# A change to a kernel

A Trainium2 kernel in Tile for eight cores. Each change is traced through the code before it is run; then its result is given, and at the end why.

## The inputs

From the reference program:

~~~python
D_MODEL = 2048
BATCH = 1
SEQ = 256
DEPTH = 2
N_MIXERS = 2
HEAD_DIM = 128
EPS = 1e-6
FOX_HEADS = D_MODEL // HEAD_DIM
FOX_BLOCK = 128
DIL_PATTERNS = ((128, 1), (512, 4), (2048, 16))
N_GROUPS = len(DIL_PATTERNS)
DIL_SPAN = 128
DIL_HEADS = D_MODEL // (2 * HEAD_DIM)
DIL_V_DIM = D_MODEL // DIL_HEADS
ALIBI_MAX_EXP = 8.0
D_FF = 4 * D_MODEL
N_FOX_LAYERS = (DEPTH + 1) // 2
N_DIL_LAYERS = DEPTH // 2
kernel_name = "fox_dilated_hybrid_trunk"
_drawn_inputs = setup_float32
def setup_float32(seed: int = 0) -> dict:
    key = jax.random.key(0)
    ks = jax.random.split(key, 16)
    D = D_MODEL
    nrm = lambda k, shape, fan_in: jax.random.normal(k, shape, jnp.float32) * fan_in ** -0.5
    x = jax.random.normal(ks[0], (BATCH, SEQ, D), jnp.float32)
    fox_qkv = nrm(ks[1], (N_FOX_LAYERS, D, 3 * FOX_HEADS * HEAD_DIM), D)
    fox_fg = 0.1 * nrm(ks[2], (N_FOX_LAYERS, D, FOX_HEADS), D)
    fox_w_in = jnp.concatenate([fox_qkv, fox_fg], axis=-1)
    fox_b_f = 3.0 + 0.1 * jax.random.normal(ks[3], (N_FOX_LAYERS, FOX_HEADS), jnp.float32)
    fox_q_gain = 1.0 + 0.02 * jax.random.normal(ks[4], (N_FOX_LAYERS, HEAD_DIM), jnp.float32)
    fox_k_gain = 1.0 + 0.02 * jax.random.normal(ks[5], (N_FOX_LAYERS, HEAD_DIM), jnp.float32)
    fox_w_out = nrm(ks[6], (N_FOX_LAYERS, FOX_HEADS * HEAD_DIM, D), FOX_HEADS * HEAD_DIM)
    dil_cols = 2 * N_GROUPS * DIL_HEADS * HEAD_DIM + DIL_HEADS * DIL_V_DIM
    dil_w_in = nrm(ks[7], (N_DIL_LAYERS, D, dil_cols), D)
    dil_q_gain = 1.0 + 0.02 * jax.random.normal(ks[8], (N_DIL_LAYERS, N_GROUPS, HEAD_DIM), jnp.float32)
    dil_k_gain = 1.0 + 0.02 * jax.random.normal(ks[9], (N_DIL_LAYERS, N_GROUPS, HEAD_DIM), jnp.float32)
    dil_w_out = nrm(ks[10], (N_DIL_LAYERS, DIL_HEADS * DIL_V_DIM, D), DIL_HEADS * DIL_V_DIM)
    mix_norm_g = 1.0 + 0.02 * jax.random.normal(ks[11], (DEPTH, D), jnp.float32)
    mlp_norm_g = 1.0 + 0.02 * jax.random.normal(ks[12], (DEPTH, D), jnp.float32)
    mlp_w_up = nrm(ks[13], (DEPTH, D, D_FF), D)
    mlp_w_down = nrm(ks[14], (DEPTH, D_FF, D), D_FF)
    return {"x": x, "fox_w_in": fox_w_in, "fox_b_f": fox_b_f, "fox_q_gain": fox_q_gain,
            "fox_k_gain": fox_k_gain, "fox_w_out": fox_w_out, "dil_w_in": dil_w_in,
            "dil_q_gain": dil_q_gain, "dil_k_gain": dil_k_gain, "dil_w_out": dil_w_out,
            "mix_norm_g": mix_norm_g, "mlp_norm_g": mlp_norm_g,
            "mlp_w_up": mlp_w_up, "mlp_w_down": mlp_w_down}
def setup_float32(seed=0):
    import zlib
    import numpy as np
    out = dict(_drawn_inputs(seed))
    spreads = {}
    factors = {'fox_b_f': 23.272,
     'fox_q_gain': 8.0,
     'fox_k_gain': 8.0,
     'dil_q_gain': 8.0,
     'dil_k_gain': 8.0,
     'mix_norm_g': 4.687}
    for name, (base, spread) in spreads.items():
        noise = np.random.default_rng([zlib.crc32(name.encode()), seed]).standard_normal(out[name].shape)
        drawn = base * np.exp(spread * noise) if base else spread * noise
        out[name] = __import__('jax').numpy.asarray(drawn.astype(out[name].dtype))
    for name, factor in factors.items():
        out[name] = (out[name] * factor).astype(out[name].dtype)
    return out
def setup_inputs():
    return {k: jnp.asarray(v).astype(jnp.bfloat16) for k, v in setup_float32(0).items()}
~~~

## The kernel

This version passes the check below.

~~~python
import ml_dtypes
import numpy as np
import concourse.bass as bass
from concourse import mybir
BF = mybir.dt.bfloat16
FH = mybir.dt.float16
F32 = mybir.dt.float32
ACT = mybir.ActivationFunctionType
ALU = mybir.AluOpType
G8 = [list(range(8))]
EPS = 1e-6
D = 2048
T = 128
PSUM = bass.MemoryType.PSUM
AXES = ("core_a", "core_b", "hbm")
def input_shard_spec():
    return {
        "fox_w_out": (None, None, AXES),
        "dil_w_out": (None, None, AXES),
        "mlp_w_up": (None, None, AXES),
        "mlp_w_down": (None, AXES, None),
        "mlp_norm_g": (None, AXES),
    }
def _dil_bias():
    i = np.arange(128)[:, None] + 128
    j = np.arange(256)[None, :]
    dist = i - j
    n = 24
    slopes = np.exp2(-8.0 * np.arange(1, n + 1, dtype=np.float32) / n).astype(np.float32).reshape(3, 8)
    tab = np.zeros((8, 128, 3, 256), np.float32)
    for g, r in enumerate((1, 4, 16)):
        ok = (dist >= 0) & (dist % r == 0) & (dist <= 128 * r)
        for h in range(8):
            tab[h, :, g, :] = np.where(ok, -slopes[g, h] * dist.astype(np.float32), np.float32(-1e30))
    return tab
def kernel(tc, ins, outs):
    nc = tc.nc
    out = outs[0]
    PACE = 4
    dep = mybir.DependencyInfo(mybir.DependencyClass.Sync, mybir.DependencyReason.DATA)
    bias_dram = nc.inline_tensor(_dil_bias().reshape(8 * 128, 768), "dil_bias_tab")
    bf = ml_dtypes.bfloat16
    eye = np.eye(128, dtype=np.float32)
    tri = (np.arange(128)[:, None] <= np.arange(128)[None, :]).astype(np.float32)
    cm = np.where(np.arange(256)[None, :] <= np.arange(128)[:, None] + 128, 0.0, -1e30).astype(np.float32)
    id_dram = nc.inline_tensor(eye.astype(bf), "const_id")
    cdram = nc.inline_tensor(np.concatenate([tri, np.ones((128, 128), np.float32), cm], axis=1).astype(bf), "const_tab")
    nc.scalar.preload_act_table_set("natural_log_exp_and_others")
    with (
        tc.tile_pool(name="cst", bufs=1) as cp,
        tc.tile_pool(name="wts", bufs=11) as wp,
        tc.tile_pool(name="buf", bufs=1) as bp,
        tc.tile_pool(name="tmp", bufs=2) as tp,
        tc.tile_pool(name="tm1", bufs=1) as t1p,
        tc.tile_pool(name="acc", bufs=4, space=PSUM) as pacc,
        tc.tile_pool(name="pS", bufs=1, space=PSUM) as pS,
        tc.tile_pool(name="psm", bufs=2, space=PSUM) as psm,
    ):
        pid = nc.sync.partition_id()
        wdmas = []
        pace = [4]
        def wdma(o, i):
            d = nc.sync.dma_start(o, i)
            p = pace[0]
            if len(wdmas) >= p:
                tc.add_manual_dep(d.ins, wdmas[-p].ins.name, dep, reason="pace")
            wdmas.append(d)
        xin = ins["x"][0]
        xt = []
        for h in range(2):
            t = bp.tile([128, D], BF, name=f"xt{h}")
            xt.append(t)
        idbf = cp.tile([128, 128], BF, name="idbf")
        prw = cp.tile([32, 128], BF, name="prw")
        bft = cp.tile([128, 2], BF, name="bft")
        cst = cp.tile([128, 512], BF, name="cst")
        nc.vector.memset(prw[:], 0.0)
        for q in range(2):
            nc.sync.dma_start(xt[0][:, q * 1024:q * 1024 + 1024], xin[0:128, q * 1024:q * 1024 + 1024])
        mg = ins["mix_norm_g"]
        nc.scalar.dma_start(idbf[:], id_dram[:, :])
        nc.scalar.dma_start(prw[0:16, :], mg[0, :].rearrange("(t p) -> t p", p=128))
        u1 = cst[:, 0:256]
        cmbf = cst[:, 256:512]
        def chunk():
            return wp.tile([128, 4128], BF, name="wch")
        w1 = ins["fox_w_in"][0].rearrange("(t p) c -> p t c", p=128)
        wq = chunk()
        wk = chunk()
        wv = chunk()
        wq1 = wq[:, 0:4096].rearrange("p (t c) -> p t c", t=16)
        wk1 = wk[:, 0:4096].rearrange("p (t c) -> p t c", t=16)
        wv1 = wv[:, :].rearrange("p (t c) -> p t c", t=16)
        for kk in range(0, 16, 4):
            wdma(wq1[:, kk:kk + 4, :], w1[:, kk:kk + 4, bass.ds(pid * 256, 256)])
            wdma(wk1[:, kk:kk + 4, :], w1[:, kk:kk + 4, bass.ds(pid * 256 + 2048, 256)])
            if kk == 4:
                nc.sync.dma_start(xt[1][:], xin[128:256, :])
        for l in range(2):
            c0 = 16 if l == 0 else 20
            nc.sync.dma_start(prw[c0:c0 + 2, :], ins["mlp_norm_g"][l, :].rearrange("(t p) -> t p", p=128))
        nc.sync.dma_start(prw[22:23, :], ins["fox_q_gain"][0:1, :])
        nc.sync.dma_start(prw[23:24, :], ins["fox_k_gain"][0:1, :])
        nc.sync.dma_start(prw[24:27, :], ins["dil_q_gain"][0])
        nc.sync.dma_start(prw[27:30, :], ins["dil_k_gain"][0])
        nc.sync.dma_start(prw[18:20, :], mg[1, bass.ds(pid * 256, 256)].rearrange("(t p) -> t p", p=128))
        nc.sync.dma_start(bft[:], ins["fox_b_f"][0:1, bass.ds(pid * 2, 2)].to_broadcast([128, 2]))
        nc.sync.dma_start(cst[:], cdram[:, :])
        for kk in range(0, 16, 4):
            wdma(wv1[:, kk:kk + 4, 0:256], w1[:, kk:kk + 4, bass.ds(pid * 256 + 4096, 256)])
            if kk == 4:
                nc.sync.dma_start(wv1[:, :, 256:258], w1[:, :, bass.ds(pid * 2 + 6144, 2)])
        xo = bp.tile([128, 2, 256], BF, name="xo")
        nc.sync.dma_start(xo[:], xin.rearrange("(h t) c -> t h c", t=128)[:, :, bass.ds(pid * 256, 256)])
        dbias = cp.tile([128, 3, 256], F32, name="dbias")
        def load_sq(src):
            c = chunk()
            v = c[:, 0:4096].rearrange("p (t c) -> p t c", t=16)
            s = src.rearrange("(t p) c -> p t c", p=128)
            for kk in range(0, 16, 2):
                wdma(v[:, kk:kk + 2, :], s[:, kk:kk + 2, :])
            return v
        def load_down(src, gidx):
            c = chunk()
            v = c[:, 0:4096].rearrange("p (t c) -> p t c", t=8)
            s = src.rearrange("(t p) c -> p t c", p=128)
            for kk in range(0, 8):
                wdma(v[:, kk:kk + 1, :], s[:, kk:kk + 1, gidx * 512:gidx * 512 + 512])
            return v
        W = {}
        def load_layer_rest(l):
            W["out", l] = load_sq(ins["fox_w_out" if l == 0 else "dil_w_out"][0])
            W["up", l] = [load_sq(ins["mlp_w_up"][l][:, g * 256:g * 256 + 256]) for g in range(4)]
            W["down", l] = [load_down(ins["mlp_w_down"][l], g) for g in range(4)]
        load_layer_rest(0)
        nc.sync.dma_start(dbias[:].rearrange("p g k -> p (g k)"), bias_dram[bass.ds(pid * 128, 128), :])
        w2 = ins["dil_w_in"][0].rearrange("(t p) c -> p t c", p=128)
        dtiles = []
        for pair in ((0, 1), (2, 3), (4, 5)):
            c = chunk()
            v = c[:, 0:4096].rearrange("p (u t c) -> p u t c", u=2, t=16)
            for u, ci in enumerate(pair):
                base = (ci % 3) * 1024 + (ci // 3) * 3072
                for kk in range(0, 16, 4):
                    wdma(v[:, u, kk:kk + 4, :], w2[:, kk:kk + 4, bass.ds(pid * 128 + base, 128)])
                dtiles.append(v[:, u])
        c = chunk()
        wv2 = c[:, 0:4096].rearrange("p (t c) -> p t c", t=16)
        for kk in range(0, 16, 4):
            for k2 in (kk, kk + 2):
                wdma(wv2[:, k2:k2 + 2, :], w2[:, k2:k2 + 2, bass.ds(pid * 256 + 6144, 256)])
        load_layer_rest(1)
        idfh = cp.tile([128, 128], FH, name="idfh")
        idf = cp.tile([128, 128], F32, name="idf")
        ones_bf = cp.tile([128, 128], BF, name="ones_bf")
        eps_bf = cp.tile([128, 128], BF, name="eps_bf")
        ones_f = cp.tile([128, 128], F32, name="ones_f")
        ones_q = cp.tile([128, 128], FH, name="ones_q")
        epst = cp.tile([128, 1], F32, name="epst")
        onet = cp.tile([128, 1], F32, name="onet")
        nc.vector.memset(ones_bf[:], 1.0)
        nc.vector.memset(epst[:], EPS)
        nc.vector.memset(onet[:], 1.0)
        nc.vector.memset(eps_bf[:], EPS / 128)
        nc.vector.memset(ones_f[:], 1.0)
        nc.vector.memset(ones_q[:], 0.125)
        pf = cp.tile([128, 32], F32, name="pf")
        bff = cp.tile([128, 2], F32, name="bff")
        sc = T ** -0.5
        nc.vector.tensor_copy(idfh[:], idbf[:])
        nc.vector.tensor_copy(idf[:], idbf[:])
        def xb(name, dt=BF):
            return bp.tile([128, 8, 256], dt, name=name)
        R = {}
        ST = {}
        hhi, hlo = {}, {}
        for h in range(2):
            hhi[h] = bp.tile([128, 16, 128], FH, name=f"hhi{h}")
            hlo[h] = bp.tile([128, 16, 128], FH, name=f"hlo{h}")
            ro = xb(f"ro{h}", FH)
            rx = xb(f"rx{h}")
            as8 = lambda t: t[:].rearrange("p (j r) f -> p j r f", j=2)
            for l in range(2):
                R["o", l, h] = ro[:]
                R["x", l, h] = rx[:]
                R["p", l, h] = as8(hlo[h]).bitcast(BF)
                R["y", l, h] = as8(hhi[h]) if l == 0 else as8(hhi[h]).bitcast(BF)
                ST["x", l, h] = bp.tile([128, 128], F32, name=f"sx{l}{h}")
                nc.vector.memset(ST["x", l, h][:], 0.0)
        for h in range(2):
            ST["y", 0, h] = bp.tile([128, 128], F32, name=f"sy{h}")
            nc.vector.memset(ST["y", 0, h][:], 0.0)
        shared = [t for t in R.values()] + [t[:] for t in ST.values()]
        keys = []
        for k in R:
            keys += [k + (0,), k + (1,)] if k[0] in "py" else [k]
        keys += [("s",) + k for k in ST]
        res = bp.tile([128, 2, 256], F32, name="res")
        khi = bp.tile([128, 2, 256], FH, name="khi")
        klo = bp.tile([128, 2, 256], FH, name="klo")
        vt1 = [bp.tile([128, 256], FH, name=f"vt1{h}") for h in range(2)]
        nlf = [bp.tile([128, 2, 2], BF, name=f"nlf{h}") for h in range(2)]
        k2t = bp.tile([128, 3, 256], FH, name="k2t")
        vt2 = [bp.tile([128, 256], FH, name=f"vt2{h}") for h in range(2)]
        with tc.collective(replica_groups=G8, shared_outs=shared, sems=len(keys)) as cc:
            sem = dict(zip(keys, cc.sems))
            def bcast(key, dst, src, acq, **kw):
                inc = cc.remote_dma_broadcast_einops(dst, src, remote_sem=sem[key], **kw)
                cc.wait_inc(sem[key], inc, acquire=[acq])
            def gather(key, src):
                bcast(key, R[key], src, R[key], repeat="R p f -> S p R f")
            def gather_piece(key, j, src):
                bcast(key + (j,), R[key][:, j], src, R[key][:, j], repeat="R p f -> S p R f")
            def a2a_piece(key, j, src):
                bcast(key + (j,), R[key][:, j], src, R[key][:, j], rearrange="R p S f -> S p R f")
            def gather_stat(key, src):
                bcast(("s",) + key, ST[key][0:8, :], src, ST[key][:], repeat="R p t -> S (R p) t")
            ev = {}
            clock = [0.0]
            def fire(key):
                ev[key] = clock[0]
            def run_tasks(tasks):
                live = [[g, 0.0, None] for g in tasks]
                while live:
                    pick, soon = None, None
                    for t in live:
                        if t[2] is not None:
                            if t[2][0] not in ev:
                                continue
                            t[1] = ev[t[2][0]] + t[2][1]
                            t[2] = None
                        if t[1] <= clock[0]:
                            pick = t
                            break
                        if soon is None or t[1] < soon:
                            soon = t[1]
                    if pick is None:
                        assert soon is not None, "no task can run"
                        clock[0] = soon
                        continue
                    try:
                        y = next(pick[0])
                    except StopIteration:
                        live.remove(pick)
                        continue
                    if isinstance(y, tuple):
                        if y[0] == "need":
                            pick[2] = (y[1], y[2])
                        elif y[0] == "w":
                            pick[1] = clock[0] + y[1]
                        else:
                            pick[1] = y[1]
                    else:
                        clock[0] += y
                        pick[1] = clock[0]
            M = 66.0
            cc_, ediag = {}, {}
            def warm():
                ps = psm.tile([128, 128], F32, name="sm")
                for i in range(54):
                    nc.tensor.matmul(ps[:], ones_bf[:], ones_bf[:], start=True, stop=True)
                yield ("until", 5800.0)
            def params():
                yield ("until", 13500.0)
                ps = psm.tile([128, 32], BF, name="sm")
                nc.tensor.transpose(ps[:], prw[:], idbf[0:32, 0:32])
                yield 60.0
                nc.vector.tensor_copy(pf[:, 16:32], ps[:, 16:32])
                nc.vector.tensor_copy(bff[:], bft[:])
                nc.vector.tensor_tensor(pf[:, 22:23], pf[:, 22:23], pf[:, 23:24], ALU.mult)
                nc.vector.tensor_scalar(pf[:, 22:23], pf[:, 22:23], sc, None, ALU.mult)
                nc.vector.tensor_scalar(pf[:, 24:27], pf[:, 24:27], sc, None, ALU.mult)
            def prep(h):
                yield ("until", 3700.0 if h == 0 else 9900.0)
                if h == 0:
                    pg = psm.tile([128, 16], BF, name="sm")
                    nc.tensor.transpose(pg[:], prw[0:16, :], idbf[0:16, 0:16])
                sq = t1p.tile([128, 1024], BF, name="sqj")
                sq1 = t1p.tile([128, 512], BF, name="sql")
                sq2 = t1p.tile([128, 512], BF, name="sqk")
                s2 = tp.tile([128, 3], F32, name="s2")
                nc.scalar.activation(sq[:], xt[h][:, 0:1024], ACT.Square, accum_out=s2[:, 0:1])
                nc.scalar.activation(sq1[:], xt[h][:, 1024:1536], ACT.Square, accum_out=s2[:, 1:2])
                nc.vector.tensor_tensor_reduce(
                    out=sq2[:], in0=xt[h][:, 1536:2048], in1=xt[h][:, 1536:2048], scale=1.0, scalar=0.0,
                    op0=ALU.mult, op1=ALU.add, accum_out=s2[:, 2:3])
                st = tp.tile([128, 8], F32, name="st")
                nc.vector.scalar_tensor_tensor(st[:, 0:1], s2[:, 0:1], s2[:, 1:2], s2[:, 2:3], ALU.add, ALU.add)
                nc.scalar.activation(st[:, 1:2], st[:, 0:1], ACT.Ln, bias=epst[:], scale=1.0 / D)
                sb = tp.tile([128, 1], BF, name="sb")
                nc.scalar.activation(sb[:], st[:, 1:2], ACT.Exp, scale=-0.5)
                dg = tp.tile([128, 128], BF, name="dg")
                nc.vector.tensor_scalar(dg[:], idbf[:], sb[:], None, ALU.mult)
                nc.scalar.activation(st[:, 2:3], st[:, 1:2], ACT.Exp, scale=-0.5)
                if h == 0:
                    nc.vector.tensor_copy(pf[:, 0:16], pg[:])
                yield ("w", 2000.0)
                hi, lo = hhi[h], hlo[h]
                for b in range(4):
                    ps = pacc.tile([128, 4, 128], F32, name="acc")
                    for i in range(4):
                        t = b * 4 + i
                        nc.tensor.matmul(ps[:, i, :], xt[h][:, t * 128:t * 128 + 128], dg[:], start=True, stop=True)
                        nc.scalar.activation(hi[:, t, :], ps[:, i, :], ACT.Copy, scale=pf[:, t:t + 1])
                        nc.vector.scalar_tensor_tensor(lo[:, t, :], ps[:, i, :], pf[:, t:t + 1], hi[:, t, :], ALU.mult, ALU.subtract)
                    yield 4 * M
                    if b == 0:
                        fire(("prep", h))
                    yield ("w", 750.0)
                cv = bp.tile([128, 1], F32, name=f"cv{h}")
                nc.vector.reciprocal(st[:, 3:4], sb[:])
                nc.vector.tensor_tensor(cv[:], st[:, 2:3], st[:, 3:4], ALU.mult)
                nc.vector.reciprocal(st[:, 4:5], cv[:])
                nc.vector.tensor_scalar(st[:, 5:6], st[:, 4:5], st[:, 4:5], EPS, ALU.mult, ALU.mult)
                ed = bp.tile([128, 128], BF, name=f"ed{h}")
                nc.vector.tensor_scalar(ed[:], idbf[:], st[:, 5:6], None, ALU.mult)
                cc_[h], ediag[h] = cv, ed
                fire(("prepend", h))
            QK, QKV2 = {}, {}
            def qk1(h):
                yield ("need", ("prep", h), 400.0)
                ps = pacc.tile([128, 4, 128], F32, name="acc")
                QK[h] = ps
                n = 0
                for k in range(16):
                    for c in range(4):
                        w = (wq1 if c < 2 else wk1)[:, k, (c % 2) * 128:(c % 2) * 128 + 128]
                        for src in (hhi[h], hlo[h]):
                            nc.tensor.matmul(ps[:, c, :], w, src[:, k, :], start=(n == 0), stop=(n == 127), skip_group_check=True)
                            n += 1
                    yield 8 * M
                    if h == 0 and k % 4 == 3:
                        yield ("until", 8600.0 + 800.0 * (k // 4))
                fire(("qk", h))
            def v1(h):
                yield ("until", 16000.0)
                yield ("need", ("prepend", h), 0.0)
                ps = pacc.tile([128, 512], F32, name="acc")
                for k in range(16):
                    nc.tensor.matmul(ps[:, 0:258], hhi[h][:, k, :], wv1[:, k, :], start=(k == 0), stop=(k == 15))
                    if k % 4 == 3:
                        yield 8 * M
                nc.vector.tensor_scalar(vt1[h][:], ps[:, 0:256], cc_[h][:], None, ALU.mult)
                y = tp.tile([128, 6, 2], F32, name="ly")
                nc.vector.scalar_tensor_tensor(y[:, 0, :], ps[:, 256:258], cc_[h][:], bff[:], ALU.mult, ALU.add)
                nc.vector.scalar_tensor_tensor(y[:, 1, :], y[:, 0, :], -1.0, y[:, 0, :], ALU.mult, ALU.max)
                nc.scalar.activation(y[:, 2, :], y[:, 1, :], ACT.Exp, scale=-1.0)
                nc.scalar.activation(y[:, 3, :], y[:, 2, :], ACT.Ln, bias=onet[:])
                nc.vector.tensor_scalar(y[:, 4, :], y[:, 0, :], -1.0, 0.0, ALU.mult, ALU.max)
                nc.vector.tensor_tensor(y[:, 5, :], y[:, 4, :], y[:, 3, :], ALU.add)
                nc.vector.tensor_copy(nlf[h][:, 0, :], y[:, 5, :])
                nc.vector.tensor_tensor(nlf[h][:, 1, :], y[:, 5, :], nlf[h][:, 0, :], ALU.subtract)
                fire(("v", h))
            rk1 = bp.tile([128, 2, 256], F32, name="rk1")
            def att1(h):
                yield ("need", ("qk", h), 150.0)
                ps = QK[h]
                ts = slice(h * 128, h * 128 + 128)
                nk = 128 * (h + 1)
                sq = t1p.tile([128, 4, 128], FH, name="hsqa")
                nc.scalar.activation(sq[:], ps[:], ACT.Square, scale=0.25)
                qhi = tp.tile([128, 2, 128], FH, name="qhi")
                qlo = tp.tile([128, 2, 128], FH, name="qlo")
                nc.vector.tensor_copy(khi[:, :, ts], ps[:, 2:4, :])
                nc.scalar.activation(qhi[:], ps[:, 0:2, :], ACT.Copy, scale=pf[:, 22:23])
                nc.vector.tensor_tensor(klo[:, :, ts], ps[:, 2:4, :], khi[:, :, ts], ALU.subtract)
                nc.vector.scalar_tensor_tensor(qlo[:], ps[:, 0:2, :], pf[:, 22:23], qhi[:], ALU.mult, ALU.subtract)
                yield ("w", 700.0)
                nr = psm.tile([128, 258], F32, name="sm")
                nc.tensor.matmul(nr[:, 0:256], ones_q[:], sq[:, 2:4, :], start=True, stop=False, skip_group_check=True)
                nc.tensor.matmul(nr[:, 0:256], ones_bf[:], ediag[h][:].unsqueeze(1).to_broadcast([128, 2, 128]), start=False, stop=False, skip_group_check=True)
                for j in range(2):
                    nc.tensor.matmul(nr[:, 256 + j:257 + j], sq[:, j, :], ones_q[:, 0:1], start=False, stop=False, skip_group_check=True)
                nc.tensor.matmul(nr[:, 256:258], ediag[h][:], ones_bf[:, 0:2], start=False, stop=True, skip_group_check=True)
                yield 6 * M
                lr = t1p.tile([128, 258], F32, name="lr")
                rq = tp.tile([128, 2], F32, name="rqc")
                nc.scalar.activation(lr[:], nr[:], ACT.Ln)
                nc.scalar.activation(rk1[:, :, ts], lr[:, 0:256].rearrange("p (a b) -> p a b", a=2), ACT.Exp, scale=-0.5)
                nc.scalar.activation(rq[:], lr[:, 256:258], ACT.Exp, scale=-0.5)
                yield ("w", 350.0)
                SC = pS.tile([128, 2, 2, 256], F32, name="S")
                S, C = SC[:, 0], SC[:, 1]
                for j in range(2):
                    o_ = S[:, j, 0:nk]
                    nc.tensor.matmul(o_, qhi[:, j, :], khi[:, j, 0:nk], start=(j == 0), stop=False, skip_group_check=True)
                    nc.tensor.matmul(o_, qlo[:, j, :], khi[:, j, 0:nk], start=False, stop=False, skip_group_check=True)
                    nc.tensor.matmul(o_, qhi[:, j, :], klo[:, j, 0:nk], start=False, stop=(j == 1), skip_group_check=True)
                yield 6 * M * (h + 1)
                yield ("need", ("v", h), 1200.0)
                nc.tensor.matmul(C[:, :, 0:nk], idbf[:], cmbf[:, 256 - nk:256].unsqueeze(1).to_broadcast([128, 2, nk]), start=True, stop=False, skip_group_check=True)
                for hh in range(h + 1):
                    for j in range(2):
                        for pc in range(2):
                            nc.tensor.matmul(C[:, j, hh * 128:nk], nlf[hh][:, pc, j:j + 1].to_broadcast([128, 128]), u1[:, 0:nk - hh * 128],
                                             start=False, stop=(hh == h and pc == 1 and j == 1), skip_group_check=True)
                yield 6 * M if h == 0 else 16 * M
                ot = tp.tile([128, 2, 128], FH, name="ot1")
                sn = t1p.tile([128, 2, nk], F32, name="sna")
                mn = tp.tile([128, 8], F32, name="mna")
                P = t1p.tile([128, 2, nk], FH, name="Pa")
                dg = tp.tile([128, 2, 128], FH, name="dgsa")
                for j in range(2):
                    nc.vector.scalar_tensor_tensor(sn[:, j, :], S[:, j, 0:nk], rq[:, j:j + 1], rk1[:, j, 0:nk], ALU.mult, ALU.mult)
                    nc.vector.tensor_tensor_reduce(out=sn[:, j, :], in0=sn[:, j, :], in1=C[:, j, 0:nk], scale=-1.0, scalar=3.0e38,
                                                   op0=ALU.add, op1=ALU.min, accum_out=mn[:, j:j + 1])
                    nc.scalar.activation(P[:, j, :], sn[:, j, :], ACT.Exp, bias=mn[:, j:j + 1], scale=-1.0, accum_out=mn[:, 2 + j:3 + j])
                for j in range(2):
                    nc.vector.reciprocal(mn[:, 4 + j:5 + j], mn[:, 2 + j:3 + j])
                    nc.vector.tensor_scalar(dg[:, j, :], idfh[:], mn[:, 4 + j:5 + j], None, ALU.mult)
                yield ("w", 1700.0 if h == 0 else 2400.0)
                pt = psm.tile([128, 2, h + 1, 128], F32, name="sm")
                PT = t1p.tile([128, 2, h + 1, 128], FH, name="PTa")
                for j in range(2):
                    for kb in range(h + 1):
                        nc.tensor.matmul(pt[:, j, kb, :], P[:, j, kb * 128:kb * 128 + 128], dg[:, j, :], start=True, stop=True)
                nc.scalar.activation(PT[:, 0], pt[:, 0], ACT.Copy)
                nc.vector.tensor_copy(PT[:, 1], pt[:, 1])
                yield 2 * M * (h + 1)
                yield ("w", 500.0)
                ops = psm.tile([128, 2, 128], F32, name="sm")
                for j in range(2):
                    for kb in range(h + 1):
                        nc.tensor.matmul(ops[:, j, :], vt1[kb][:, j * 128:j * 128 + 128], PT[:, j, kb, :], start=(kb == 0), stop=(kb == h))
                yield 2 * M * (h + 1)
                nc.vector.tensor_copy(ot[:], ops[:])
                gather(("o", 0, h), ot[:].rearrange("p a b -> p (a b)"))
                yield ("w", 400.0)
                fire(("o", 0, h))
            def own_res():
                yield ("until", 18000.0)
                for h in range(2):
                    ps = psm.tile([128, 2, 128], BF, name="sm")
                    for j in range(2):
                        nc.tensor.transpose(ps[:, j, :], xo[:, h, j * 128:j * 128 + 128], idbf[:])
                    nc.vector.tensor_copy(res[:, :, h * 128:h * 128 + 128], ps[:])
                    yield 2 * M
                fire("res")
            def send_stat(key, sq):
                ps = psm.tile([128, 128], F32, name="sm")
                for j in range(2):
                    nc.tensor.matmul(ps[:], ones_bf[:], sq[:, j, :], start=(j == 0), stop=(j == 1))
                row = tp.tile([1, 128], F32, name="srow")
                nc.scalar.activation(row[:], ps[0:1, :], ACT.Copy)
                gather_stat(key, row[:])
            def outp(l, h):
                yield ("need", ("o", l, h), XL)
                if l == 0:
                    yield ("need", "res", 0.0)
                w = W["out", l]
                r = R["o", l, h]
                ps = pacc.tile([128, 2, 128], F32, name="acc")
                for c in range(2):
                    for k in range(16):
                        nc.tensor.matmul(ps[:, c, :], w[:, k, c * 128:c * 128 + 128],
                                         r[:, k // 2, (k % 2) * 128:(k % 2) * 128 + 128], start=(k == 0), stop=(k == 15))
                        if k % 8 == 7:
                            yield 8 * M
                rs = res[:, :, h * 128:h * 128 + 128]
                nc.vector.tensor_tensor(rs, rs, ps[:], ALU.add)
                xs = tp.tile([128, 2, 128], BF, name="xs")
                c0 = 16 if l == 0 else 20
                nc.vector.tensor_tensor(xs[:], rs, pf[:, c0:c0 + 2].unsqueeze(2).to_broadcast([128, 2, 128]), ALU.mult)
                gather(("x", l, h), xs[:].rearrange("p a b -> p (a b)"))
                sq = tp.tile([128, 2, 128], BF, name="ssq")
                nc.scalar.activation(sq[:], rs, ACT.Square)
                yield ("w", 700.0)
                fire(("x", l, h))
                send_stat(("x", l, h), sq)
                yield 2 * M
            r1, aT, resT = {}, {}, {}
            def rstat(l, h):
                ps = psm.tile([128, 128], F32, name="sm")
                nc.tensor.matmul(ps[:], ones_f[:], ST["x", l, h][:], start=True, stop=True)
                r = bp.tile([128, 128], F32, name=f"r1{l}{h}")
                nc.scalar.activation(r[:], ps[:], ACT.Ln, bias=epst[:], scale=1.0 / D)
                nc.scalar.activation(r[:], r[:], ACT.Exp, scale=-0.5)
                r1[l, h] = r
            def res_t(h):
                yield ("need", ("x", 1, h), 0.0)
                ps = psm.tile([128, 2, 128], F32, name="sm")
                for j in range(2):
                    nc.tensor.transpose(ps[:, j, :], res[:, j, h * 128:h * 128 + 128], idf[:])
                yield 8 * M
                t = bp.tile([128, 2, 128], F32, name=f"resT{h}")
                nc.vector.tensor_copy(t[:], ps[:])
                resT[h] = t
            def up(l, h):
                yield ("need", ("x", l, h), XL)
                r = R["x", l, h]
                a = tp.tile([128, 8, 128], BF, name="aT")
                aT[l, h] = a
                for b in range(2):
                    ps = pacc.tile([128, 4, 128], F32, name="acc")
                    for c in range(4):
                        f = b * 4 + c
                        w = W["up", l][f // 2]
                        for k in range(16):
                            nc.tensor.matmul(ps[:, c, :], w[:, k, (f % 2) * 128:(f % 2) * 128 + 128],
                                             r[:, k // 2, (k % 2) * 128:(k % 2) * 128 + 128], start=(k == 0), stop=(k == 15))
                            if k % 8 == 7:
                                yield 8 * M
                    if b == 0:
                        rstat(l, h)
                        yield 4 * M
                    u = tp.tile([128, 4, 128], F32, name="u")
                    nc.vector.scalar_tensor_tensor(u[:], ps[:], 0.0, r1[l, h][:].unsqueeze(1).to_broadcast([128, 4, 128]), ALU.max, ALU.mult)
                    nc.scalar.activation(a[:, b * 4:b * 4 + 4, :], u[:], ACT.Square)
                fire(("a", l, h))
            def down(l, h):
                yield ("need", ("a", l, h), 1300.0)
                a = aT[l, h]
                sp = bp.tile([128, 2, 8, 128], BF, name=f"xt{h}")
                for j in range(2):
                    for b in range(2):
                        ps = pacc.tile([128, 4, 128], F32, name="acc")
                        if l == 0:
                            for s4 in range(4):
                                s_ = 4 * b + s4
                                w = W["down", l][s_ // 2]
                                c0 = (s_ % 2) * 256 + j * 128
                                for k in range(8):
                                    nc.tensor.matmul(ps[:, s4, :], w[:, k, c0:c0 + 128], a[:, k, :], start=(k == 0), stop=(k == 7))
                                yield 8 * M
                        else:
                            for k in range(8):
                                for g in range(2):
                                    w = W["down", l][2 * b + g][:, k, :].rearrange("p (r q) -> p r q", r=2)
                                    nc.tensor.matmul(ps[:, 2 * g:2 * g + 2, :], a[:, k, :], w[:, :, j * 128:j * 128 + 128],
                                                     start=(k == 0 and g == 0), stop=(k == 7 and g == 1), skip_group_check=True)
                                if k % 2:
                                    yield 8 * M
                        d = sp[:, j, 4 * b:4 * b + 4, :]
                        nc.scalar.activation(d[:, 0:2], ps[:, 0:2], ACT.Copy)
                        nc.vector.tensor_copy(d[:, 2:4], ps[:, 2:4])
                    a2a_piece(("p", l, h), j, sp[:, j])
                    fire(("p", l, h, j))
            def tree(l, h, j):
                r = R["p", l, h][:, j]
                t1 = tp.tile([128, 128], F32, name="t1")
                nc.vector.tensor_reduce(t1[:], r.rearrange("p r f -> p f r"), mybir.AxisListType.X, ALU.add)
                return t1[:]
            def reduce0(h):
                us = tp.tile([128, 2, 128], FH, name="us")
                sq = tp.tile([128, 2, 128], BF, name="ssq")
                for j in range(2):
                    yield ("need", ("p", 0, h, j), XL)
                    t = tree(0, h, j)
                    yield ("w", 1200.0)
                    rs = res[:, j, h * 128:h * 128 + 128]
                    nc.vector.tensor_tensor(rs, rs, t, ALU.add)
                    nc.vector.scalar_tensor_tensor(us[:, j, :], rs, pf[:, 18 + j:19 + j], r1[0, h][:], ALU.mult, ALU.mult)
                    gather_piece(("y", 0, h), j, us[:, j, :])
                    nc.scalar.activation(sq[:, j, :], rs, ACT.Square)
                    yield ("w", 700.0)
                    fire(("y", h, j))
                send_stat(("y", 0, h), sq)
                yield 2 * M
            def reduce1(h):
                for j in range(2):
                    yield ("need", ("p", 1, h, j), XL)
                    yt = tp.tile([128, 128], BF, name="yt")
                    if h == 0 or j == 0:
                        t = tree(1, h, j)
                        yield ("w", 1200.0)
                    else:
                        t = psm.tile([128, 128], F32, name="sm")[:]
                        for r in range(8):
                            nc.tensor.matmul(t, idbf[:], R["p", 1, h][:, j, r, :], start=(r == 0), stop=(r == 7))
                        yield 8 * M
                    nc.vector.tensor_tensor(yt[:], resT[h][:, j, :], t, ALU.add)
                    gather_piece(("y", 1, h), j, yt[:])
                    dst = out[0, h * 128:h * 128 + 128, :].rearrange("p (r j f) -> p j r f", r=8, j=2)
                    nc.sync.dma_start(dst[:, j], R["y", 1, h][:, j])
            def qkv2(h):
                r = R["y", 0, h]
                X = pacc.tile([128, 4, 128], F32, name="acc")
                Y = pacc.tile([128, 4, 128], F32, name="acc")
                for j in range(2):
                    yield ("need", ("y", h, j), XL)
                    for rr in range(8):
                        k = 2 * rr + j
                        n = j * 8 + rr
                        for ci in range(6):
                            o_ = X[:, ci, :] if ci < 4 else Y[:, ci - 4, :]
                            nc.tensor.matmul(o_, dtiles[ci][:, k, :], r[:, j, rr, :], start=(n == 0 and ci in (0, 4)),
                                             stop=(n == 15 and ci == 3), skip_group_check=True)
                        nc.tensor.matmul(Y[:, 2:4, :], r[:, j, rr, :], wv2[:, k, :], start=False, stop=(n == 15), skip_group_check=True)
                        yield 8 * M
                sq = t1p.tile([128, 6, 128], FH, name="hsq2")
                nc.scalar.activation(sq[:, 0:4, :], X[:], ACT.Square, scale=0.25)
                nc.scalar.activation(sq[:, 4:6, :], Y[:, 0:2, :], ACT.Square, scale=0.25)
                qf = t1p.tile([128, 6, 128], F32, name="qf2")
                for ci in range(6):
                    src = X[:, ci, :] if ci < 4 else Y[:, ci - 4, :]
                    nc.vector.tensor_scalar(qf[:, ci, :], src, pf[:, 24 + ci:25 + ci], None, ALU.mult)
                vf = tp.tile([128, 256], F32, name="vf2")
                nc.scalar.activation(vf[:], Y[:, 2:4, :].rearrange("p a b -> p (a b)"), ACT.Copy)
                ps = psm.tile([128, 128], F32, name="sm")
                nc.tensor.matmul(ps[:], ones_f[:], ST["y", 0, h][:], start=True, stop=True)
                yield 4 * M
                e = tp.tile([128, 2, 128], F32, name="e2")
                nc.vector.tensor_scalar(e[:, 0, :], ps[:], 1.0 / D, EPS, ALU.mult, ALU.add)
                nc.vector.tensor_tensor(e[:, 1, :], r1[0, h][:], r1[0, h][:], ALU.mult)
                nc.vector.tensor_tensor(e[:, 0, :], e[:, 0, :], e[:, 1, :], ALU.mult)
                eb = tp.tile([128, 128], BF, name="eb")
                nc.vector.tensor_copy(eb[:], e[:, 0, :])
                QKV2[h] = (sq, qf, vf, eb, e)
                fire(("qkv2", h))
            def att2(h):
                yield ("need", ("qkv2", h), 0.0)
                sq, qf, vf, eb, e = QKV2[h]
                ts = slice(h * 128, h * 128 + 128)
                nk = 128 * (h + 1)
                yield ("w", 1100.0)
                sa = psm.tile([128, 3, 128], F32, name="sm")
                sb_ = psm.tile([128, 3, 128], F32, name="sm")
                rr = []
                for g, (ss, o0) in enumerate(((sa, 0), (sb_, 3))):
                    nc.tensor.matmul(ss[:], ones_q[:], sq[:, o0:o0 + 3, :], start=True, stop=False)
                    nc.tensor.matmul(ss[:], eps_bf[:], eb[:].unsqueeze(1).to_broadcast([128, 3, 128]), start=False, stop=True)
                    rq = t1p.tile([128, 3, 128], F32, name=f"rq2{g}")
                    nc.scalar.activation(rq[:], ss[:], ACT.Ln)
                    nc.scalar.activation(rq[:], rq[:], ACT.Exp, scale=-0.5)
                    rr.append(rq)
                yield 12 * M
                q = t1p.tile([128, 3, 128], FH, name="q2t")
                nc.vector.tensor_tensor(q[:], qf[:, 0:3, :], rr[0][:], ALU.mult)
                nc.vector.tensor_tensor(k2t[:, :, ts], qf[:, 3:6, :], rr[1][:], ALU.mult)
                yield ("w", 1500.0)
                pc = psm.tile([128, 2], F32, name="sm")
                nc.tensor.matmul(pc[:], e[:, 0, :], ones_f[:, 0:2], start=True, stop=True)
                yield 4 * M
                cv = tp.tile([128, 2], F32, name="cv2")
                nc.scalar.activation(cv[:], pc[:], ACT.Ln, scale=1.0 / 128)
                nc.scalar.activation(cv[:], cv[:], ACT.Exp, scale=-0.5)
                nc.vector.tensor_scalar(vt2[h][:], vf[:], cv[:, 0:1], None, ALU.mult)
                yield ("w", 1300.0)
                S = pS.tile([128, 3, nk], F32, name="S")
                for g in range(3):
                    nc.tensor.matmul(S[:, g, :], q[:, g, :], k2t[:, g, 0:nk], start=True, stop=True)
                yield 3 * M * (h + 1)
                sn = t1p.tile([128, 3, nk], F32, name="snb")
                mn = tp.tile([128, 4], F32, name="mnb")
                nc.vector.tensor_tensor_reduce(out=sn[:], in0=S[:], in1=dbias[:, :, 256 - nk:256], scale=-1.0, scalar=3.0e38,
                                               op0=ALU.add, op1=ALU.min, accum_out=mn[:, 0:1])
                P = t1p.tile([128, 3 * nk], FH, name="Pb")
                nc.scalar.activation(P[:], sn[:].rearrange("p a b -> p (a b)"), ACT.Exp, bias=mn[:, 0:1], scale=-1.0, accum_out=mn[:, 1:2])
                nc.vector.reciprocal(mn[:, 2:3], mn[:, 1:2])
                dg = tp.tile([128, 128], FH, name="dgsb")
                nc.vector.tensor_scalar(dg[:], idfh[:], mn[:, 2:3], None, ALU.mult)
                yield ("w", 1500.0 if h == 0 else 2300.0)
                pt = psm.tile([128, h + 1, 128], F32, name="sm")
                for kb in range(h + 1):
                    for g in range(3):
                        c0 = g * nk + kb * 128
                        nc.tensor.matmul(pt[:, kb, :], P[:, c0:c0 + 128], dg[:], start=(g == 0), stop=(g == 2))
                yield 3 * M * (h + 1)
                PT = tp.tile([128, h + 1, 128], FH, name="PTb")
                nc.scalar.activation(PT[:], pt[:], ACT.Copy)
                yield ("w", 500.0)
                ops = psm.tile([128, 2, 128], F32, name="sm")
                for j in range(2):
                    for kb in range(h + 1):
                        nc.tensor.matmul(ops[:, j, :], vt2[kb][:, j * 128:j * 128 + 128], PT[:, kb, :], start=(kb == 0), stop=(kb == h))
                yield 2 * M * (h + 1)
                ot = tp.tile([128, 2, 128], FH, name="ot2")
                nc.vector.tensor_copy(ot[:], ops[:])
                gather(("o", 1, h), ot[:].rearrange("p a b -> p (a b)"))
                yield ("w", 400.0)
                fire(("o", 1, h))
            XL = 3600.0
            chains = [warm(), prep(0), params(), prep(1), att1(0), att1(1), reduce0(0), reduce0(1), att2(0), att2(1), reduce1(0), reduce1(1)]
            outs_ = [outp(0, 0), outp(0, 1), outp(1, 0), outp(1, 1)]
            heavy = [qk1(0), v1(0), qk1(1), v1(1), own_res(), up(0, 0), down(0, 0), up(0, 1), down(0, 1), qkv2(0), qkv2(1),
                     up(1, 0), res_t(0), down(1, 0), up(1, 1), res_t(1), down(1, 1)]
            with tc.manual_schedule():
                run_tasks(chains + outs_ + heavy)
~~~

## The check

Each version is built for the chip and then run in the instruction-level simulator with its race detector on. The run must end, and the outputs must be finite and agree with the reference within bounds. A version can fail by a data race, a semaphore race, a deadlock, NaN or inf, wrong values, a read of memory that it has not written, or a refusal by the build. The simulator fills memory that was never written with NaN and refuses most reads of bytes that still belong to an earlier tile. Tile gives a tile its slot at its first write; tiles of one tag take their slots in the order in which the code first writes them, while other ready work may be reordered; a deadlock over slots is found when the kernel is built.

## Change 1, to the kernel above

~~~diff
--- before.py
+++ after.py
@@ -166,6 +166,8 @@
         nc.vector.memset(ones_q[:], 0.125)
         pf = cp.tile([128, 32], F32, name="pf")
         bff = cp.tile([128, 2], F32, name="bff")
+        gq4 = cp.tile([128, 4], F32, name="gq4")
+        nc.vector.memset(gq4[:], 1.0)
         sc = T ** -0.5
         nc.vector.tensor_copy(idfh[:], idbf[:])
         nc.vector.tensor_copy(idf[:], idbf[:])
@@ -196,8 +198,6 @@
             keys += [k + (0,), k + (1,)] if k[0] in "py" else [k]
         keys += [("s",) + k for k in ST]
         res = bp.tile([128, 2, 256], F32, name="res")
-        khi = bp.tile([128, 2, 256], FH, name="khi")
-        klo = bp.tile([128, 2, 256], FH, name="klo")
         vt1 = [bp.tile([128, 256], FH, name=f"vt1{h}") for h in range(2)]
         nlf = [bp.tile([128, 2, 2], BF, name=f"nlf{h}") for h in range(2)]
         k2t = bp.tile([128, 3, 256], FH, name="k2t")
@@ -268,10 +268,10 @@
                 nc.vector.tensor_copy(pf[:, 16:32], ps[:, 16:32])
                 nc.vector.tensor_copy(bff[:], bft[:])
                 nc.vector.tensor_tensor(pf[:, 22:23], pf[:, 22:23], pf[:, 23:24], ALU.mult)
-                nc.vector.tensor_scalar(pf[:, 22:23], pf[:, 22:23], sc, None, ALU.mult)
+                nc.vector.tensor_scalar(gq4[:, 0:2], pf[:, 22:23].to_broadcast([128, 2]), sc, None, ALU.mult)
                 nc.vector.tensor_scalar(pf[:, 24:27], pf[:, 24:27], sc, None, ALU.mult)
             def prep(h):
-                yield ("until", 3700.0 if h == 0 else 9900.0)
+                yield ("until", 3700.0 if h == 0 else 8700.0)
                 if h == 0:
                     pg = psm.tile([128, 16], BF, name="sm")
                     nc.tensor.transpose(pg[:], prw[0:16, :], idbf[0:16, 0:16])
@@ -296,17 +296,22 @@
                     nc.vector.tensor_copy(pf[:, 0:16], pg[:])
                 yield ("w", 2000.0)
                 hi, lo = hhi[h], hlo[h]
-                for b in range(4):
+                t0 = 0
+                for nb in (2, 2, 4, 4, 4):
                     ps = pacc.tile([128, 4, 128], F32, name="acc")
-                    for i in range(4):
-                        t = b * 4 + i
+                    tt = slice(t0, t0 + nb)
+                    for i in range(nb):
+                        t = t0 + i
                         nc.tensor.matmul(ps[:, i, :], xt[h][:, t * 128:t * 128 + 128], dg[:], start=True, stop=True)
-                        nc.scalar.activation(hi[:, t, :], ps[:, i, :], ACT.Copy, scale=pf[:, t:t + 1])
-                        nc.vector.scalar_tensor_tensor(lo[:, t, :], ps[:, i, :], pf[:, t:t + 1], hi[:, t, :], ALU.mult, ALU.subtract)
-                    yield 4 * M
-                    if b == 0:
+                    yield nb * M
+                    hf = tp.tile([128, 4, 128], F32, name="hf")
+                    nc.vector.tensor_tensor(hf[:, 0:nb], ps[:, 0:nb], pf[:, tt].unsqueeze(2).to_broadcast([128, nb, 128]), ALU.mult)
+                    nc.scalar.activation(hi[:, tt, :], hf[:, 0:nb], ACT.Copy)
+                    nc.vector.tensor_tensor(lo[:, tt, :], hf[:, 0:nb], hi[:, tt, :], ALU.subtract)
+                    if t0 == 0:
                         fire(("prep", h))
-                    yield ("w", 750.0)
+                    t0 += nb
+                    yield ("w", 150.0 * nb)
                 cv = bp.tile([128, 1], F32, name=f"cv{h}")
                 nc.vector.reciprocal(st[:, 3:4], sb[:])
                 nc.vector.tensor_tensor(cv[:], st[:, 2:3], st[:, 3:4], ALU.mult)
@@ -316,9 +321,9 @@
                 nc.vector.tensor_scalar(ed[:], idbf[:], st[:, 5:6], None, ALU.mult)
                 cc_[h], ediag[h] = cv, ed
                 fire(("prepend", h))
-            QK, QKV2 = {}, {}
+            QK, QKV2, QH, QL = {}, {}, {}, {}
             def qk1(h):
-                yield ("need", ("prep", h), 400.0)
+                yield ("need", ("prep", h), 900.0)
                 ps = pacc.tile([128, 4, 128], F32, name="acc")
                 QK[h] = ps
                 n = 0
@@ -359,12 +364,13 @@
                 nk = 128 * (h + 1)
                 sq = t1p.tile([128, 4, 128], FH, name="hsqa")
                 nc.scalar.activation(sq[:], ps[:], ACT.Square, scale=0.25)
-                qhi = tp.tile([128, 2, 128], FH, name="qhi")
-                qlo = tp.tile([128, 2, 128], FH, name="qlo")
-                nc.vector.tensor_copy(khi[:, :, ts], ps[:, 2:4, :])
-                nc.scalar.activation(qhi[:], ps[:, 0:2, :], ACT.Copy, scale=pf[:, 22:23])
-                nc.vector.tensor_tensor(klo[:, :, ts], ps[:, 2:4, :], khi[:, :, ts], ALU.subtract)
-                nc.vector.scalar_tensor_tensor(qlo[:], ps[:, 0:2, :], pf[:, 22:23], qhi[:], ALU.mult, ALU.subtract)
+                qkf = t1p.tile([128, 4, 128], F32, name="qkf")
+                nc.vector.tensor_tensor(qkf[:], ps[:], gq4[:].unsqueeze(2).to_broadcast([128, 4, 128]), ALU.mult)
+                qh = bp.tile([128, 4, 128], FH, name=f"qkh{h}")
+                ql = bp.tile([128, 4, 128], FH, name=f"qkl{h}")
+                QH[h], QL[h] = qh, ql
+                nc.scalar.activation(qh[:], qkf[:], ACT.Copy)
+                nc.vector.tensor_tensor(ql[:], qkf[:], qh[:], ALU.subtract)
                 yield ("w", 700.0)
                 nr = psm.tile([128, 258], F32, name="sm")
                 nc.tensor.matmul(nr[:, 0:256], ones_q[:], sq[:, 2:4, :], start=True, stop=False, skip_group_check=True)
@@ -381,11 +387,13 @@
                 yield ("w", 350.0)
                 SC = pS.tile([128, 2, 2, 256], F32, name="S")
                 S, C = SC[:, 0], SC[:, 1]
-                for j in range(2):
-                    o_ = S[:, j, 0:nk]
-                    nc.tensor.matmul(o_, qhi[:, j, :], khi[:, j, 0:nk], start=(j == 0), stop=False, skip_group_check=True)
-                    nc.tensor.matmul(o_, qlo[:, j, :], khi[:, j, 0:nk], start=False, stop=False, skip_group_check=True)
-                    nc.tensor.matmul(o_, qhi[:, j, :], klo[:, j, 0:nk], start=False, stop=(j == 1), skip_group_check=True)
+                n = 0
+                for j in range(2):
+                    for kb in range(h + 1):
+                        o_ = S[:, j, kb * 128:kb * 128 + 128]
+                        for lt, rt in ((QH[h], QH[kb]), (QH[h], QL[kb]), (QL[h], QH[kb])):
+                            nc.tensor.matmul(o_, lt[:, j, :], rt[:, 2 + j, :], start=(n == 0), stop=(n == 6 * (h + 1) - 1), skip_group_check=True)
+                            n += 1
                 yield 6 * M * (h + 1)
                 yield ("need", ("v", h), 1200.0)
                 nc.tensor.matmul(C[:, :, 0:nk], idbf[:], cmbf[:, 256 - nk:256].unsqueeze(1).to_broadcast([128, 2, nk]), start=True, stop=False, skip_group_check=True)
@@ -531,8 +539,10 @@
                                 if k % 2:
                                     yield 8 * M
                         d = sp[:, j, 4 * b:4 * b + 4, :]
-                        nc.scalar.activation(d[:, 0:2], ps[:, 0:2], ACT.Copy)
-                        nc.vector.tensor_copy(d[:, 2:4], ps[:, 2:4])
+                        if b == 0:
+                            nc.vector.tensor_copy(d, ps[:])
+                        else:
+                            nc.scalar.activation(d, ps[:], ACT.Copy)
                     a2a_piece(("p", l, h), j, sp[:, j])
                     fire(("p", l, h, j))
             def tree(l, h, j):
~~~

### Trace

1. The hunks, in order.
 - `gq4`, a new [128,4] F32 tile in `cp`, memset to 1.0.
 - `khi` and `klo` leave `bp`.
 - `params` writes `gq4[:, 0:2]` instead of scaling `pf[:, 22:23]`; `prep(1)` starts at 8700.
 - `prep` runs blocks (2,2,4,4,4) through a new `tp` tile `hf`, with the evacuation after the yield.
 - `qk1` waits 900 after `prep`.
 - `att1` gets `qkf` in `t1p` and `qkh{h}`, `qkl{h}` in `bp`; `qhi` and `qlo` leave `tp`.
 - The S matmuls run per key block.
 - `down` evacuates whole [128,4,128] blocks, DVE for b=0 and ACT for b=1.

2. Is `gq4[:, 0:2]` written before `att1(0)` reads it? The write is in `params` at 13500, so the generator clock decides the emission order. `prep(0)` runs at 3700 and waits to 5700; its first block yields 2*66=132, so `fire(("prep", 0))` happens at 5832. `qk1(0)` is ready at 6732 and needs 16 trips of 528, so it ends no earlier than 15180. `params` stands before `att1(0)` in `chains` and is due at 13500, so it is emitted first. Columns 2 and 3 keep the memset 1.0, which leaves k unscaled.

3. `pf[:, 22:23]` no longer holds `sc`. Its readers were the scaling line, `qhi` and `qlo`; the latter two are gone. `gq4[:, 0:2]` = q_gain*k_gain*sc, the former factor for q. The product is the same.

4. Can `qk1(0)` read `hhi[0][:, k, :]` before its write is emitted? The writes now come after `yield nb * M`. Tiles 0,1 are written at 5832 and tiles 2,3 at 6264. Tiles 4-7 start at 6564 and are written at 6828; `qk1(0)` is ready by then, but `prep(0)` is earlier in the list. `qk1` k=0 goes 6828 to 7356 and k=1 to 7884. `prep(0)`, due at 7428, emits tiles 8-11 and writes them at 8148. k=2 ends at 8676, k=3 at 9204. Tiles 12-15 are then emitted and written at 9468, and k=4 starts there. Every k has its write emitted ahead, and Tile's dependency tracking orders the rest.

5. For h=1, `prep(1)` is picked at about 9468, after the last `prep(0)` block but before `prep(0)`'s tail, due at 10068. Both hold `st`, `sb`, `dg`, two tags each with bufs=2, one tile per half. `sqj`, `sql`, `sqk` have bufs=1, and the first half's uses are already complete in emission order. `qk1(1)` sits behind `qk1(0)` in `heavy` and needs its own event plus 900. Within 900 the first four tiles (132+300+132) are written, and further blocks have priority over heavy work; the first trips of 528 each leave room for tiles 4-7 by k=4.

6. PSUM slots: `acc` has four. A `prep` block stays open over one yield, but `prep` resumes before any heavy task because only `warm`, `prep(0)` and `params` precede it, and none of them opens another block that could starve it. Open at worst: one prep block, QK0, `v1(0)`, QK1. QK0's readers are emitted soon after its event, since `att1(0)` outranks heavy work. No write waits on a release emitted later. Banks remain 4 + 2 + 2 = 8.

7. `hf` operands: `ps[:, 0:nb]` is the only PSUM input, beside a broadcast of `pf[:, tt]` in SBUF. For nb=2 only slots 0 and 1 of `ps` and `hf` are written and read. `hi` is fp16 of the F32 product and `lo` the rest, the values computed before. The last block has t0=12, tt=12..15, and total 2+2+4+4+4=16.

8. `qkf` has one PSUM input too. ACT writes `qh`, DVE subtracts into `ql`; each half has its own name, so `att1(1)` does not overwrite `qkh0`. `QH[0]` exists when `att1(1)` runs, since QK0 fires first.

9. S accumulation. `S = SC[:, 0]` is 2*256*4=2048 bytes, one bank; C is the next. For h=0, n runs 0..5; for h=1, 0..11, stop at 11. Only n=0 starts. The Trainium skill's PSUM page says such a start clears the whole bank's bits, after which the first matmul on each clear column overwrites and later ones add. Each 128-column block gets three products: hi·hi, hi·lo, lo·hi. `rt[:, 2 + j, :]` selects k. Correct.

10. `down`: both b halves of `sp[:, j]` are filled before `a2a_piece`; d is [128,4,128] as is `ps[:]`. bf16 goes to SBUF, so no narrow PSUM write.

11. Space: does the growth fit? Bytes per partition, padded to 32.
 - `wts`: 11*8256 = 90816.
 - `cst`: 6944 with `gq4` at 32.
 - `buf`: xt 8192, xo 1024, hhi/hlo 16384, ro/rx 16384, stats 3072, res 2048, vt1 1024, nlf 64, k2t 1536, vt2 1024, rk1 2048, cv 64, ed 512, r1 2048, resT 2048, qkh/qkl 4096 = 61568.
 - `tmp`: 14112 per buffer, hf 2048 among it; doubled 28224.
 - `tm1`: sqj/sql/sqk 4096, hsqa 1024, qkf 2048, lr 1056, sna 2048, Pa 1024, PTa 1024, hsq2 1536, qf2 3072, rq2 3072, q2t 768, snb 3072, Pb 1536 = 25376.
 The total is 212928. 208 KiB is 212992, so 64 bytes remain. The Trainium skill's SBUF page gives 224 less 16 KiB, about 208. The printed tiles fit, but any small reserve outside these pools would exceed it; none is printed.

12. Weighing: order, values, slots and bits all close. The riskiest new access is `qk1`'s read of `hhi` behind the deferred evacuation, closed by `prep`'s place in `chains` and the 900 wait. The remaining risk is the 64-byte margin, which would show as a build refusal. The printed sum fits, so a pass is expected, with a build refusal the chief alternative.

Verdict before the run: it passes the check (chance of passing: 66 in 100).

### Result

The version was refused by the build.

~~~text
ValueError: Not enough space for pool "tm1" with 24.78125 kb per partition, max_allocated=0 in MemoryType.SB. There was 24.6875 kb per partition left
Pool allocated at kernel.py:64
~~~

## Trying a fix

The message says `tm1` needs 24.78125 KiB, 25376 bytes, with 24.6875 KiB, 25280 bytes, left: 96 short. Step 11 has the same 25376 but concludes that 64 bytes remain. Of 212992 bytes, 187712 are taken before `tm1`; the printed `wts`, `cst`, `buf` and `tmp` tiles sum to 187552, so 160 bytes are likely held outside them. The `hf` line sets the fault off: 2048 bytes in `tp` with two buffers, 4096 in all. A repair must free at least 96 bytes. `up` already has `u` in `tp`, with the same shape and dtype. Both tiles are written and last read between two yields, so one tag can serve both. That frees 4096 bytes, keeps double buffering and undoes no part of the change.

~~~diff
--- before.py
+++ after.py
@@ -305,5 +305,5 @@
                         nc.tensor.matmul(ps[:, i, :], xt[h][:, t * 128:t * 128 + 128], dg[:], start=True, stop=True)
                     yield nb * M
-                    hf = tp.tile([128, 4, 128], F32, name="hf")
+                    hf = tp.tile([128, 4, 128], F32, name="u")
                     nc.vector.tensor_tensor(hf[:, 0:nb], ps[:, 0:nb], pf[:, tt].unsqueeze(2).to_broadcast([128, nb, 128]), ALU.mult)
                     nc.scalar.activation(hi[:, tt, :], hf[:, 0:nb], ACT.Copy)
~~~

Sharing the tag lowers `tmp` from 28224 to 24128 bytes, so `tm1` finds 29376 bytes for its 25376 and 4000 remain. The new risk is a slot wait between `hf` and `u`; each has all its readers emitted before the next yield, so no cycle over slots can form. A second fault in the regrouped `prep`, in `att1` or in the accumulation of S, hidden by the refusal, is the remaining doubt; steps 4, 8 and 9 hold on recount. Chance of passing: 86 in 100.

The patched version passed the check.

The run confirms that the shared tag `u` makes room and that the regrouped code passes; the patched version was not run on a chip. The patch cures the fault for the check and gives up only separate slots for `hf` and `u`. "The `hf` line sets the fault off" is too narrow: `gq4` and `qkf` grow the pools too, by 2080 bytes, while `qkh{h}` and `qkl{h}` only take the 4096 bytes that `khi`, `klo`, `qhi` and `qlo` free. Giving `qkf` the tag `qf2` would free 2048 bytes, untested.

## Why change 1 failed

The build needs every tag's size times its `bufs`, summed over the pools, to fit the room that Tile has. The sizes come from the code; the room comes from the message. Before the change, 6080 spare bytes protected these lines: the printed pools needed 206752 of 212832, which is the 25280 left in the message plus the 187552 of the printed tiles before `tm1`. Change 1 adds 32 for `gq4`, 4096 for `hf`, 2048 for `qkf` and 4096 for `qkh{h}` and `qkl{h}`, and frees 4096 with `khi`, `klo`, `qhi` and `qlo`. The net growth, 6176, exceeds the spare.

On a chip. The build refuses this version, so no program exists and nothing reaches a chip.

The trace in hindsight. Step 11 found the right place and stopped too early. Its tile sums recount correctly. The fault is the line "208 KiB is 212992, so 64 bytes remain". It took a limit that the Trainium skill's SBUF page gives only as about 208 KiB to be exact, and dismissed a possible reserve because "none is printed". "The printed tiles fit" in the same step and "The printed sum fits" in step 12 rest on that line and are false too. The kernel before the change proved room only for its own need. A margin that thin gave no ground for a pass. Step 12 named a build refusal as the chief alternative but ranked it second.

The patched version passed with the `qk1(0)` order, the 16 tiles of `prep`, the eight banks and the S accumulation left as they were. Step 5 has two slips that change nothing: `st`, `sb` and `dg` are three tags, not two, and the first 132 of its "132+300+132" falls before the event, since `fire(("prep", h))` comes after the first `yield nb * M`. No second fault showed.

To carry over. When a change adds tiles to pools that nearly fill SBUF, add up every tag times its `bufs` in bytes and compare against a limit known exactly. A margin of tens of bytes under an approximate figure such as 208 KiB does not close the step.
